# A change to a kernel

A Trainium2 kernel in Tile. Each change is traced through the code before it is run; then its result is given, and at the end why.

## The inputs

From the reference program:

~~~python
D_MODEL = 1024
BATCH = 1
SEQ = 256
DEPTH = 1
N_HEADS = 8
HEAD_DIM = D_MODEL // N_HEADS
ATTN_WIDTH = N_HEADS * HEAD_DIM
CONV_WIDTH = D_MODEL
CONV_KERNEL = 31
MOBA_BLOCK = 256
MOBA_TOPK = 3
Q_CHUNK = 64
D_FF = -(-8 * D_MODEL // (3 * 256)) * 256
EPS = 1e-6
IN_SPLITS = (CONV_WIDTH, CONV_WIDTH, ATTN_WIDTH, ATTN_WIDTH, ATTN_WIDTH, D_MODEL, D_MODEL)
IN_WIDTH = sum(IN_SPLITS)
kernel_name = 'hybrid_conformer_conv_moba_swiglu'
_first_inputs = setup_inputs
_narrow_inputs = setup_inputs
_drawn_inputs = setup_inputs
def setup_inputs(seed: int = 0) -> dict:
    key = jax.random.key(seed)
    ks = jax.random.split(key, 20)
    f32 = jnp.float32
    def nrm(k, shape, fan_in):
        return jax.random.normal(k, shape, f32) * (fan_in ** -0.5)
    def gain(k, shape):
        return 1.0 + 0.01 * jax.random.normal(k, shape, f32)
    def bias(k, shape):
        return 0.01 * jax.random.normal(k, shape, f32)
    return {
        'x': jax.random.normal(ks[0], (BATCH, SEQ, D_MODEL), f32),
        'norm1_g': gain(ks[1], (DEPTH, D_MODEL)),
        'w_in': nrm(ks[2], (DEPTH, D_MODEL, IN_WIDTH), D_MODEL),
        'dw_w': nrm(ks[3], (DEPTH, CONV_KERNEL, CONV_WIDTH), CONV_KERNEL),
        'dw_b': bias(ks[4], (DEPTH, CONV_WIDTH)),
        'conv_ln_g': gain(ks[5], (DEPTH, CONV_WIDTH)),
        'conv_ln_b': bias(ks[6], (DEPTH, CONV_WIDTH)),
        'w_conv_out': nrm(ks[7], (DEPTH, CONV_WIDTH, D_MODEL), CONV_WIDTH),
        'q_norm_g': gain(ks[8], (DEPTH, HEAD_DIM)),
        'k_norm_g': gain(ks[9], (DEPTH, HEAD_DIM)),
        'w_attn_out': nrm(ks[10], (DEPTH, ATTN_WIDTH, D_MODEL), ATTN_WIDTH),
        'w_out': nrm(ks[11], (DEPTH, D_MODEL, D_MODEL), D_MODEL),
        'norm2_g': gain(ks[12], (DEPTH, D_MODEL)),
        'w_ffn_gate': nrm(ks[13], (DEPTH, D_MODEL, D_FF), D_MODEL),
        'w_ffn_up': nrm(ks[14], (DEPTH, D_MODEL, D_FF), D_MODEL),
        'w_ffn_down': nrm(ks[15], (DEPTH, D_FF, D_MODEL), D_FF),
    }
def setup_inputs(seed=0):
    import zlib
    import numpy as np
    out = dict(_first_inputs(seed))
    spreads = {}
    factors = {'norm1_g': 8.0,
     'dw_b': 7.615,
     'conv_ln_g': 8.0,
     'conv_ln_b': 8.0,
     'q_norm_g': 8.0,
     'k_norm_g': 8.0,
     'norm2_g': 8.0}
    for name, (base, spread) in spreads.items():
        noise = np.random.default_rng([zlib.crc32(name.encode()), seed]).standard_normal(out[name].shape)
        drawn = base * np.exp(spread * noise) if base else spread * noise
        out[name] = __import__('jax').numpy.asarray(drawn.astype(out[name].dtype))
    for name, factor in factors.items():
        out[name] = (out[name] * factor).astype(out[name].dtype)
    return out
def setup_inputs(seed=0):
    out = dict(_narrow_inputs(seed))
    wider = {'dw_b': 4.81, 'conv_ln_g': 7.59, 'conv_ln_b': 7.52, 'norm2_g': 4.64}
    for name, times in wider.items():
        mean = out[name].mean()
        out[name] = (mean + times * (out[name] - mean)).astype(out[name].dtype)
    return out
def setup_inputs(seed=0):
    import zlib
    import numpy as np
    out = dict(_drawn_inputs(seed))
    spreads = {}
    factors = {}
    for name, (base, spread) in spreads.items():
        noise = np.random.default_rng([zlib.crc32(name.encode()), seed]).standard_normal(out[name].shape)
        drawn = base * np.exp(spread * noise) if base else spread * noise
        out[name] = __import__('jax').numpy.asarray(drawn.astype(out[name].dtype))
    for name, factor in factors.items():
        out[name] = (out[name] * factor).astype(out[name].dtype)
    return out
~~~

## The kernel

This version passes the check below. Lines that stand in the diff are not repeated here, as marked.

~~~python
# ... lines 1 to 3 stand in the diff
from concourse import mybir
from concourse.masks import make_identity
# ... lines 6 to 11 stand in the diff
P = 128
D = 1024
S = 256
T = S // P
H = 8
KC = 31
FF = 2816
KD = D // P
KF = FF // P
CW = 512
G = 2
EPS = 1e-6
BIG = 1e30
N_DW = KD * KC
C_G1, C_DB, C_LG, C_LB, C_G2 = (N_DW + KD * i for i in range(5))
# ... lines 27 to 36 stand in the diff
    cst = ctx.enter_context(tc.tile_pool(name="cst", bufs=1))
    wp = ctx.enter_context(tc.tile_pool(name="wp", bufs=1))
    t8 = ctx.enter_context(tc.tile_pool(name="t8", bufs=2))
    sm = ctx.enter_context(tc.tile_pool(name="sm", bufs=2))
# ... lines 41 to 121 stand in the diff
                       allow_small_or_imprecise_dtypes=True)
# ... lines 123 to 348 stand in the diff
    from concourse.bass_utils import run_bass_kernel_spmd
    def cols(w):
        k, n = w.shape
        return w.reshape(k // (G * P), G, P, n // CW, CW).transpose(3, 0, 2, 1, 4)
    def vec(v):
        return v.reshape(-1, P).T
    i = {name: np.asarray(a) for name, a in inputs.items()}
    x = i["x"].reshape(S, D)
    gate, up = i["w_ffn_gate"][0], i["w_ffn_up"][0]
    gu = np.stack([gate.reshape(D, FF // 256, 256), up.reshape(D, FF // 256, 256)], axis=2).reshape(D, 2 * FF)
# ... lines 359 to 369 stand in the diff
        "w_gu": cols(gu),
        "w_dn": cols(i["w_ffn_down"][0]),
    }
    nc = bacc.Bacc("TRN2", target_bir_lowering=False, num_devices=1)
    feed, args = {}, []
    for name, a in arrays.items():
        a = np.ascontiguousarray(a)
        feed[f"in_{name}"] = a
        args.append(nc.dram_tensor(f"in_{name}", a.shape, mybir.dt.from_np(a.dtype), kind="ExternalInput").ap())
    o = nc.dram_tensor("out_0", (S, D), F32, kind="ExternalOutput").ap()
    with tile.TileContext(nc) as tc:
        hybrid_block(tc, *args, o)
    r = run_bass_kernel_spmd(nc, [feed], core_ids=[0])
    return r.results[0]["out_0"].reshape(1, S, D)
~~~

## The check

Each version is built for the chip and then run in the instruction-level simulator with its race detector on. The run must end, and the outputs must be finite and agree with the reference within bounds. A version can fail by a data race, a semaphore race, a deadlock, NaN or inf, wrong values, a read of memory that it has not written, or a refusal by the build. The simulator fills memory that was never written with NaN and refuses most reads of bytes that still belong to an earlier tile. Tile gives a tile its slot at its first write; tiles of one tag take their slots in the order in which the code first writes them, while other ready work may be reordered; a deadlock over slots is found when the kernel is built.

## Change 1, to the kernel above

~~~diff
--- before.py
+++ after.py
@@ -1,3 +1,4 @@
+from collections import defaultdict
 from contextlib import ExitStack
 import concourse.bass as bass
 import concourse.tile as tile
@@ -6,6 +7,7 @@
 from concourse._compat import with_exitstack
 F32 = mybir.dt.float32
 F32R = mybir.dt.float32r
+BF16 = mybir.dt.bfloat16
 AF = mybir.ActivationFunctionType
 ALU = mybir.AluOpType
 PSUM = bass.MemoryType.PSUM
@@ -27,10 +29,16 @@
 C_QG = N_DW + 5 * KD
 C_KG = C_QG + 1
 N_PAR = C_KG + 1
-RAW_BUFS = 6
-SPL_BUFS = 7
-DMA_AHEAD = 12
-SPLIT_AHEAD = 6
+RAW_BUFS = 5
+SPL_BUFS = 8
+AHEAD = 6
+TAPS = 5
+HEAD_STEP = 3
+WARM = 8
+class Chunk:
+    def __init__(self, name, w, lhs, nk, done):
+        self.name, self.w, self.lhs, self.nk, self.done = name, w, lhs, nk, done
+        self.acc = None
 @with_exitstack
 def hybrid_block(ctx: ExitStack, tc: tile.TileContext, x, xT, par, w_in, w_co, w_ao, w_o, w_gu, w_dn, out):
     nc = tc.nc
@@ -41,81 +49,63 @@
     ps = ctx.enter_context(tc.tile_pool(name="ps", bufs=1, space=PSUM))
     early = ctx.enter_context(ExitStack())
     ea = early.enter_context(tc.tile_pool(name="ea", bufs=1))
-    pieces = []
-    for w, order, nk in (
-        (w_in, (2, 0, 3, 1, 4, 6, 8, 5, 7, 9, 10, 11, 12, 13), KD),
-        (w_ao, (0, 1), KD),
-        (w_co, (0, 1), KD),
-        (w_o, (0, 1), KD),
-        (w_gu, range(FF // 256), KD),
-        (w_dn, (0, 1), KF),
-    ):
-        for c in order:
-            pieces += [w[c, g] for g in range(nk // G)]
+    ctx.enter_context(tc.manual_schedule())
+    def bank(name, *shape):
+        return ps.tile([P, *shape], F32, tag="tr", bufs=4, name=name)
+    slots = []
+    jobs, late = defaultdict(list), defaultdict(list)
+    def add(*chunks):
+        n = chunks[0].nk // G
+        parts = [range(n)] if len(chunks) == 1 else [range(n // 2), range(n // 2, n)]
+        for part in parts:
+            for c in chunks:
+                slots.extend((c, g) for g in part)
     raw, hi, lo = {}, {}, {}
-    at = {"dma": 0, "split": 0, "use": 0}
+    at = {"dma": 0, "split": 0}
     def stream_dma(upto):
-        while at["dma"] < min(upto, len(pieces)):
+        while at["dma"] < min(upto, len(slots)):
             i = at["dma"]
+            c, g = slots[i]
             raw[i] = wp.tile([P, G, CW], F32, tag="raw", bufs=RAW_BUFS, name=f"raw{i}")
-            nc.sync.dma_start(raw[i], pieces[i])
+            nc.sync.dma_start(raw[i], c.w[g])
             at["dma"] += 1
     def stream_split(upto):
-        while at["split"] < min(upto, len(pieces)):
+        while at["split"] < min(upto, len(slots)):
             i = at["split"]
-            stream_dma(i + 1)
             hi[i] = wp.tile([P, G, CW], F32R, tag="whi", bufs=SPL_BUFS, name=f"whi{i}")
             lo[i] = wp.tile([P, G, CW], F32R, tag="wlo", bufs=SPL_BUFS, name=f"wlo{i}")
             r = raw.pop(i)
             nc.scalar.copy(hi[i], r)
             nc.vector.tensor_sub(lo[i], r, hi[i].bitcast(F32))
             at["split"] += 1
-    side = []
-    def drain(n):
-        for _ in range(min(n, len(side))):
-            side.pop(0)()
-    def chunk(lhs, nk, per_piece=0, t_outer=False):
-        xh, xl = lhs
-        acc = [ps.tile([P, CW], F32, tag="mm", bufs=4, name=f"mm{at['use']}_{t}") for t in range(T)]
-        n = nk // G
-        first = at["use"]
-        mine = []
-        for g in range(n):
-            i = first + g
-            stream_dma(i + DMA_AHEAD)
-            stream_split(i + SPLIT_AHEAD)
-            if not t_outer:
-                for j in range(G):
-                    k = g * G + j
-                    for t in range(T):
-                        mm(acc[t], xh, xl, i, j, k, t, nk)
-                hi.pop(i), lo.pop(i)
-            drain(per_piece)
-        at["use"] += n
-        return acc
-    def mm(a, xh, xl, i, j, k, t, nk):
-        tok = slice(t * P, (t + 1) * P)
-        nc.tensor.matmul(a, xh[:, k, tok], hi[i][:, j, :], start=(k == 0), stop=False)
-        nc.tensor.matmul(a, xh[:, k, tok], lo[i][:, j, :], start=False, stop=False)
-        nc.tensor.matmul(a, xl[:, k, tok], hi[i][:, j, :], start=False, stop=(k == nk - 1))
     def pair(name):
         return (
             t8.tile([P, KD, S], F32R, tag="t8h", name=name + "h"),
             t8.tile([P, KD, S], F32R, tag="t8l", name=name + "l"),
         )
+    def mm3(c, i, g, t):
+        xh, xl = c.lhs()
+        tok = slice(t * P, (t + 1) * P)
+        for j in range(G):
+            k = g * G + j
+            nc.tensor.matmul(c.acc[t], xh[:, k, tok], hi[i][:, j, :], start=(k == 0), stop=False)
+            nc.tensor.matmul(c.acc[t], xh[:, k, tok], lo[i][:, j, :], start=False, stop=False)
+            nc.tensor.matmul(c.acc[t], xl[:, k, tok], hi[i][:, j, :], start=False, stop=(k == c.nk - 1))
     prm = cst.tile([P, N_PAR], F32, name="prm")
     nc.scalar.dma_start(prm, par)
     xt = ea.tile([P, KD, S], F32, tag="vs", name="xt")
-    nc.sync.dma_start(xt[:, 0:2, :], xT[:, 0:2, :])
-    stream_dma(1)
-    nc.sync.dma_start(xt[:, 2:8, :], xT[:, 2:8, :])
-    stream_dma(5)
     xs = cst.tile([P, T, D], F32, name="xs")
-    nc.scalar.dma_start(xs, x.rearrange("(t p) d -> p t d", p=P))
+    warm = cst.tile([P, CW], BF16, name="warm")
+    nc.vector.memset(warm, 0.0)
+    wps = bank("wps", CW)
+    for _ in range(WARM):
+        nc.tensor.matmul(wps, warm[:, :P], warm, start=True, stop=True)
     ident = cst.tile([P, P], F32, name="ident")
     make_identity(nc, ident)
     mhalf = cst.tile([P, 8], F32, name="mhalf")
     nc.gpsimd.memset(mhalf, -0.5)
+    aT = ea.tile([P, KD, KC - 1 + S], F32, tag="aT", name="aT")
+    nc.gpsimd.memset(aT[:, :, : KC - 1], 0.0)
     dist = cst.tile([P, 3, P], F32, name="dist")
     for b, base in ((0, 0), (1, -P), (2, 0)):
         nc.gpsimd.iota(dist[:, b, :], pattern=[[1, P]], base=base, channel_multiplier=-1,
@@ -123,226 +113,373 @@
     for b in (0, 2):
         nc.gpsimd.affine_select(out=dist[:, b, :], in_=dist[:, b, :], compare_op=ALU.is_ge, fill=-BIG,
                                 base=0, pattern=[[-1, P]], channel_multiplier=1)
-    aT = ea.tile([P, KD, KC - 1 + S], F32, tag="aT", name="aT")
-    nc.gpsimd.memset(aT[:, :, : KC - 1], 0.0)
-    gqs = cst.tile([P, 1], F32, name="gqs")
-    nc.vector.tensor_scalar_mul(gqs, prm[:, C_QG : C_QG + 1], float(P) ** -0.5)
     def rsqrt_mean(o, ss, n, width):
         nc.vector.tensor_scalar(o, ss, 1.0 / n, EPS, op0=ALU.mult, op1=ALU.add)
         nc.gpsimd.tensor_tensor(o, o, mhalf[:, :width], op=ALU.pow)
-    xg = pair("xg")
-    for k in range(KD):
-        g = prm[:, C_G1 + k : C_G1 + k + 1]
-        nc.scalar.activation(xg[0][:, k, :], xt[:, k, :], AF.Copy, scale=g)
-        nc.vector.scalar_tensor_tensor(xg[1][:, k, :], xt[:, k, :], g, xg[0][:, k, :].bitcast(F32),
-                                       op0=ALU.mult, op1=ALU.subtract)
-        if k == 1:
-            stream_split(2)
-    junk = wp.tile([P, D], F32, tag="junk", name="junk")
-    ss = sm.tile([P, T], F32, name="ss")
-    for t in range(T):
-        nc.scalar.activation(junk, xs[:, t, :], AF.Square, accum_out=ss[:, t : t + 1])
+    xg, aoT, yT, mT, hT = {}, {}, {}, {}, {}
     rstd = cst.tile([P, T], F32, name="rstd")
-    rsqrt_mean(rstd, ss, D, T)
+    rhalf = cst.tile([P, T], F32, name="rhalf")
+    rstd2 = cst.tile([P, T], F32, name="rstd2")
+    gqs = cst.tile([P, 1], F32, name="gqs")
     def r1(t):
         return rstd[:, t : t + 1]
-    cacc = ea.tile([P, KD, S], F32, tag="cacc", name="cacc")
+    cacc = {}
+    yt = {}
+    bst = sm.tile([P, T, 4, 6], F32, bufs=1, name="bst")
+    mv = sm.tile([P, T, 2], F32, bufs=1, name="mv")
+    lr = sm.tile([P, T], F32, bufs=1, name="lr")
+    taps = []
     def conv_tap(j, k):
         w = prm[:, j * KC + k : j * KC + k + 1]
         src = aT[:, j, k : k + S]
+        if j not in cacc:
+            both = ea.tile([P, 2, S], F32, tag="cacc", bufs=2, name=f"cacc{j}")
+            cacc[j], cacc[j + 1] = both[:, 0, :], both[:, 1, :]
         if k == 0:
-            nc.vector.tensor_scalar(cacc[:, j, :], src, w, prm[:, C_DB + j : C_DB + j + 1],
+            nc.vector.tensor_scalar(cacc[j], src, w, prm[:, C_DB + j : C_DB + j + 1],
                                     op0=ALU.mult, op1=ALU.add)
         else:
-            nc.vector.scalar_tensor_tensor(cacc[:, j, :], src, w, cacc[:, j, :], op0=ALU.mult, op1=ALU.add)
-    def conv_block(b, gate, up):
+            nc.vector.scalar_tensor_tensor(cacc[j], src, w, cacc[j], op0=ALU.mult, op1=ALU.add)
+    def run_taps(slot, n):
+        for _ in range(min(n, len(taps))):
+            p, k, j = taps.pop(0)
+            conv_tap(2 * p + j, k)
+            if k == KC - 1 and j == 1:
+                jobs[slot + 1].append(lambda: norm_stats(p))
+                if p == KD // 2 - 1:
+                    late[slot + 1].append(norm_scale)
+                    jobs[slot + 2].append(lambda: norm_back(0))
+                    jobs[slot + 3].append(lambda: norm_back(1))
+    def conv_done(p):
+        def done(slot, acc):
+            a = {}
+            def gate():
+                for t in range(T):
+                    sg = sm.tile([P, 256], F32, tag="e0", name=f"csg{p}{t}")
+                    nc.scalar.activation(sg, acc[t][:, :256], AF.Sigmoid, scale=r1(t))
+                    a[t] = sm.tile([P, 256], F32, tag="e1", name=f"ca{p}{t}")
+                    nc.vector.scalar_tensor_tensor(a[t], acc[t][:, 256:], r1(t), sg, op0=ALU.mult, op1=ALU.mult)
+            def turn():
+                tr = bank(f"atr{p}", 2, S)
+                for j in range(2):
+                    for t in range(T):
+                        nc.tensor.transpose(tr[:, j, t * P : (t + 1) * P], a[t][:, j * P : (j + 1) * P], ident)
+                nc.scalar.copy(aT[:, 2 * p : 2 * p + 2, KC - 1 :], tr)
+                taps.extend((p, k, j) for k in range(KC) for j in range(2))
+            jobs[slot + 1].append(gate)
+            jobs[slot + 2].append(turn)
+        return done
+    def norm_stats(p):
+        if not yt:
+            yt[0] = ea.tile([P, T, D], F32, tag="yt", name="yt")
+        tr = bank(f"ytr{p}", T, 256)
         for t in range(T):
-            sg = sm.tile([P, CW], F32, tag="e0", name=f"csg{b}{t}")
-            nc.scalar.activation(sg, gate[t], AF.Sigmoid, scale=r1(t))
-            a = sm.tile([P, CW], F32, tag="e1", name=f"ca{b}{t}")
-            nc.vector.scalar_tensor_tensor(a, up[t], r1(t), sg, op0=ALU.mult, op1=ALU.mult)
-            tr = ps.tile([P, 4, P], F32, tag="tr", bufs=2, name=f"atr{b}{t}")
-            for j in range(4):
-                nc.tensor.transpose(tr[:, j, :], a[:, j * P : (j + 1) * P], ident)
-            o = KC - 1 + t * P
-            nc.scalar.copy(aT[:, 4 * b : 4 * b + 4, o : o + P], tr)
-        for j0 in (0, 2):
-            for k in range(KC):
-                for j in (j0, j0 + 1):
-                    side.append(lambda j=4 * b + j, k=k: conv_tap(j, k))
+            for j in range(2):
+                nc.tensor.transpose(tr[:, t, j * P : (j + 1) * P], cacc[2 * p + j][:, t * P : (t + 1) * P], ident)
+        nc.scalar.copy(yt[0][:, :, p * 256 : (p + 1) * 256], tr)
+        for t in range(T):
+            nc.vector.bn_stats(bst[:, t, p, :], tr[:, t, :])
+    def norm_scale():
+        for t in range(T):
+            nc.vector.bn_aggr(mv[:, t, :], bst[:, t])
+        nc.vector.tensor_scalar_add(lr, mv[:, :, 1], EPS)
+        nc.gpsimd.tensor_tensor(lr, lr, mhalf[:, :T], op=ALU.pow)
+        for t in range(T):
+            nc.vector.tensor_scalar(yt[0][:, t, :], yt[0][:, t, :], mv[:, t, 0:1], lr[:, t : t + 1],
+                                    op0=ALU.subtract, op1=ALU.mult)
+    def norm_back(half):
+        if not yT:
+            yT[0] = pair("y")
+        yh, yl = yT[0]
+        for k2 in (4 * half, 4 * half + 2):
+            tr = bank(f"yb{k2}", 2, S)
+            sl = sm.tile([P, 2, S], F32, tag="u", name=f"sl{k2}")
+            for j in range(2):
+                k = k2 + j
+                for t in range(T):
+                    nc.tensor.transpose(tr[:, j, t * P : (t + 1) * P], yt[0][:, t, k * P : (k + 1) * P], ident)
+                nc.scalar.activation(sl[:, j, :], tr[:, j, :], AF.Silu, bias=prm[:, C_LB + k : C_LB + k + 1],
+                                     scale=prm[:, C_LG + k : C_LG + k + 1])
+            nc.scalar.copy(yh[:, k2 : k2 + 2, :], sl)
+            nc.vector.tensor_sub(yl[:, k2 : k2 + 2, :], sl, yh[:, k2 : k2 + 2, :].bitcast(F32))
+    vs = {}
+    qk = {}
+    def normed(name, b):
+        def done(slot, acc):
+            st = {}
+            def squares():
+                sq = st["sq"] = sm.tile([P, T, 4], F32, tag="sq", name="sq")
+                for t in range(T):
+                    for h in range(4):
+                        junk = sm.tile([P, P], F32, tag="junk", name="junk")
+                        nc.scalar.activation(junk, acc[t][:, h * P : (h + 1) * P], AF.Square, scale=r1(t),
+                                             accum_out=sq[:, t, h : h + 1])
+            def root():
+                m = st["m"] = sm.tile([P, T, 4], F32, tag="m", name="m")
+                rsqrt_mean(m.rearrange("p t h -> p (t h)"), st["sq"].rearrange("p t h -> p (t h)"), P, 8)
+                for t in range(T):
+                    nc.vector.tensor_scalar_mul(m[:, t, :], m[:, t, :], r1(t))
+            def scale():
+                o = qk[name, b] = ea.tile([P, T, CW], F32, tag=name, name=f"{name}{b}")
+                for h in range(4):
+                    for t in range(T):
+                        nc.scalar.activation(o[:, t, h * P : (h + 1) * P], acc[t][:, h * P : (h + 1) * P], AF.Copy,
+                                             scale=st["m"][:, t, h : h + 1])
+            jobs[slot + 1].append(squares)
+            late[slot + 1].append(root)
+            jobs[slot + 2].append(scale)
+        return done
+    def v_done(b):
+        def done(slot, acc):
+            def evac():
+                if not vs:
+                    vs[0] = ea.tile([P, T, D], F32, tag="vs", name="vs")
+                for t in range(T):
+                    nc.scalar.activation(vs[0][:, t, b * CW : (b + 1) * CW], acc[t], AF.Copy, scale=r1(t))
+            jobs[slot + 1].append(evac)
+            for i in range(4):
+                head(slot + 1 + HEAD_STEP * i, 4 * b + i)
+        return done
+    def head(slot, h):
+        hs = slice((h % 4) * P, (h % 4 + 1) * P)
+        vh = slice(h * P, (h + 1) * P)
+        halves = ((0, slice(0, 1)), (1, slice(1, 3)))
+        s = {}
+        def turn():
+            tq = bank(f"tq{h}", 4, P)
+            for i, n in enumerate("qk"):
+                for t in range(T):
+                    nc.tensor.transpose(tq[:, 2 * i + t, :], qk[n, h // 4][:, t, hs], ident)
+            s["q"] = sm.tile([P, S], F32, tag="qT", name=f"qT{h}")
+            s["k"] = sm.tile([P, S], F32, tag="kT", name=f"kT{h}")
+            nc.scalar.activation(s["q"], tq[:, 0:2, :], AF.Copy, scale=gqs)
+            nc.scalar.activation(s["k"], tq[:, 2:4, :], AF.Copy, scale=prm[:, C_KG : C_KG + 1])
+            s["bias"] = sm.tile([P, 3, P], F32, tag="bias", name=f"bias{h}")
+            nc.scalar.mul(s["bias"], dist, 2.0 ** (-8.0 * (h + 1) / H))
+        def score():
+            s["sc"] = bank(f"sc{h}", 4, P)
+            nc.tensor.matmul(s["sc"][:, 0, :], s["q"][:, :P], s["k"][:, :P], start=True, stop=True)
+            nc.tensor.matmul(s["sc"][:, 1:3, :], s["q"][:, P:], s["k"], start=True, stop=True)
+        def soft():
+            sx = s["bias"]
+            p = s["p"] = sm.tile([P, 3, P], F32, tag="p", name=f"p{h}")
+            nmx = sm.tile([P, T], F32, tag="nmx", name=f"nmx{h}")
+            den = sm.tile([P, T], F32, tag="den", name=f"den{h}")
+            for t, b in halves:
+                nc.vector.tensor_tensor_reduce(sx[:, b, :], s["sc"][:, b, :], s["bias"][:, b, :], scale=-1.0,
+                                               scalar=3.0e38, op0=ALU.add, op1=ALU.min, accum_out=nmx[:, t : t + 1])
+            for t, b in halves:
+                nc.scalar.activation(p[:, b, :], sx[:, b, :], AF.Exp, bias=nmx[:, t : t + 1], scale=-1.0,
+                                     accum_out=den[:, t : t + 1])
+            s["den"] = den
+        def divide():
+            nc.vector.reciprocal(s["den"], s["den"])
+            for t, b in halves:
+                nc.scalar.activation(s["p"][:, b, :], s["p"][:, b, :], AF.Copy, scale=s["den"][:, t : t + 1])
+        def turn_p():
+            tp = bank(f"tp{h}", 4, P)
+            for i in range(3):
+                nc.tensor.transpose(tp[:, i, :], s["p"][:, i, :], ident)
+            s["pT"] = sm.tile([P, 3, P], F32, tag="pT", name=f"pT{h}")
+            nc.scalar.copy(s["pT"], tp[:, 0:3, :])
+        def values():
+            if not aoT:
+                aoT[0] = pair("ao")
+            pv = bank(f"pv{h}", S)
+            nc.tensor.matmul(pv, vs[0][:, 0, vh], s["pT"][:, 0:2, :], start=True, stop=False)
+            nc.tensor.matmul(pv[:, P:], vs[0][:, 1, vh], s["pT"][:, 2, :], start=False, stop=True)
+            nc.scalar.copy(aoT[0][0][:, h, :], pv)
+            s["pv"] = pv
+        def rest():
+            nc.vector.tensor_sub(aoT[0][1][:, h, :], s["pv"], aoT[0][0][:, h, :].bitcast(F32))
+        jobs[slot].append(turn)
+        jobs[slot + 1].append(score)
+        late[slot + 1].append(soft)
+        late[slot + 2].append(divide)
+        jobs[slot + 3].append(turn_p)
+        jobs[slot + 4].append(values)
+        late[slot + 4].append(rest)
+    sgs = ea.tile([P, 2, T, D], F32, tag="sgs", name="sgs")
+    mg = sgs[:, 1]
+    def gate_done(i, b):
+        def done(slot, acc):
+            def evac():
+                for t in range(T):
+                    nc.scalar.activation(sgs[:, i, t, b * CW : (b + 1) * CW], acc[t], AF.Tanh,
+                                         scale=rhalf[:, t : t + 1])
+            jobs[slot + 1].append(evac)
+        return done
+    def attn_done(b):
+        cols = slice(b * CW, (b + 1) * CW)
+        def done(slot, acc):
+            def evac():
+                for t in range(T):
+                    nc.vector.scalar_tensor_tensor(mg[:, t, cols], mg[:, t, cols], 1.0, acc[t],
+                                                   op0=ALU.add, op1=ALU.mult)
+            late[slot + 1].append(evac)
+        return done
+    def merge_done(b):
+        cols = slice(b * CW, (b + 1) * CW)
+        def done(slot, acc):
+            def evac():
+                for t in range(T):
+                    u = sm.tile([P, CW], F32, tag="u", name=f"u{b}{t}")
+                    nc.vector.scalar_tensor_tensor(u, sgs[:, 0, t, cols], 1.0, acc[t], op0=ALU.add, op1=ALU.mult)
+                    nc.vector.tensor_add(mg[:, t, cols], mg[:, t, cols], u)
+            def turn():
+                if not mT:
+                    mT[0] = pair("m")
+                mh, ml = mT[0]
+                for k2 in (4 * b, 4 * b + 2):
+                    tr = bank(f"mtr{k2}", 2, S)
+                    for j in range(2):
+                        for t in range(T):
+                            nc.tensor.transpose(tr[:, j, t * P : (t + 1) * P],
+                                                mg[:, t, (k2 + j) * P : (k2 + j + 1) * P], ident)
+                    nc.scalar.activation(mh[:, k2 : k2 + 2, :], tr, AF.Copy, scale=0.5)
+                    nc.vector.scalar_tensor_tensor(ml[:, k2 : k2 + 2, :], tr, 0.5, mh[:, k2 : k2 + 2, :].bitcast(F32),
+                                                   op0=ALU.mult, op1=ALU.subtract)
+            jobs[slot + 1].append(evac)
+            jobs[slot + 3].append(turn)
+        return done
+    s2 = sm.tile([P, T, 2], F32, bufs=1, name="s2")
+    def out_done(b):
+        cols = slice(b * CW, (b + 1) * CW)
+        def done(slot, acc):
+            def evac():
+                for t in range(T):
+                    nc.vector.tensor_add(xs[:, t, cols], xs[:, t, cols], acc[t])
+            def turn():
+                if not hT:
+                    hT[0] = pair("h")
+                hh, hl = hT[0]
+                for k2 in (4 * b, 4 * b + 2):
+                    tr = bank(f"htr{k2}", 2, S)
+                    for j in range(2):
+                        k = k2 + j
+                        g = prm[:, C_G2 + k : C_G2 + k + 1]
+                        for t in range(T):
+                            nc.tensor.transpose(tr[:, j, t * P : (t + 1) * P], xs[:, t, k * P : (k + 1) * P], ident)
+                        nc.scalar.activation(hh[:, k, :], tr[:, j, :], AF.Copy, scale=g)
+                        nc.vector.scalar_tensor_tensor(hl[:, k, :], tr[:, j, :], g, hh[:, k, :].bitcast(F32),
+                                                       op0=ALU.mult, op1=ALU.subtract)
+            def squares():
+                for t in range(T):
+                    junk = sm.tile([P, CW], F32, tag="u", name="junk2")
+                    nc.scalar.activation(junk, xs[:, t, cols], AF.Square, accum_out=s2[:, t, b : b + 1])
+                if b:
+                    nc.vector.tensor_add(rstd2, s2[:, :, 0], s2[:, :, 1])
+                    rsqrt_mean(rstd2, rstd2, D, T)
+            jobs[slot + 1].append(evac)
+            jobs[slot + 2].append(turn)
+            late[slot + 2].append(squares)
+        return done
+    ff = {}
+    def ffn_done(c):
+        def done(slot, acc):
+            f = {}
+            def gate():
+                for t in range(T):
+                    r = rstd2[:, t : t + 1]
+                    sg = sm.tile([P, 256], F32, tag="e0", name=f"fs{c}{t}")
+                    nc.scalar.activation(sg, acc[t][:, :256], AF.Silu, scale=r)
+                    f[t] = sm.tile([P, 256], F32, tag="e1", name=f"f{c}{t}")
+                    nc.vector.scalar_tensor_tensor(f[t], acc[t][:, 256:], r, sg, op0=ALU.mult, op1=ALU.mult)
+            def turn():
+                if not ff:
+                    early.close()
+                    late_pool = ctx.enter_context(tc.tile_pool(name="ff", bufs=1))
+                    ff[0] = (late_pool.tile([P, KF, S], F32R, name="fh"), late_pool.tile([P, KF, S], F32R, name="fl"))
+                fh, fl = ff[0]
+                k2 = slice(2 * c, 2 * c + 2)
+                tr = bank(f"ftr{c}", 2, S)
+                for j in range(2):
+                    for t in range(T):
+                        nc.tensor.transpose(tr[:, j, t * P : (t + 1) * P], f[t][:, j * P : (j + 1) * P], ident)
+                nc.scalar.copy(fh[:, k2, :], tr)
+                nc.vector.tensor_sub(fl[:, k2, :], tr, fh[:, k2, :].bitcast(F32))
+            jobs[slot + 1].append(gate)
+            jobs[slot + 2].append(turn)
+        return done
+    def store(b, t, acc, parts):
+        w = CW // parts
+        for i in range(parts):
+            cols = slice(b * CW + i * w, b * CW + (i + 1) * w)
+            o = sm.tile([P, w], F32, tag="u", name=f"o{b}{t}{i}")
+            nc.vector.tensor_add(o, acc[t][:, i * w : (i + 1) * w], xs[:, t, cols])
+            nc.sync.dma_start(out[t * P : (t + 1) * P, cols], o)
+    def down_done(b):
+        def done(slot, acc):
+            if b == 0:
+                late[slot + 1].append(lambda: [store(b, t, acc, 1) for t in range(T)])
+        return done
+    for p in range(KD // 2):
+        add(Chunk(f"conv{p}", w_in[p], lambda: xg[0], KD, conv_done(p)))
     for b in range(2):
-        gate = chunk(xg, KD, 4 if b else 0)
-        up = chunk(xg, KD, 4 if b else 0)
-        conv_block(b, gate, up)
-    vs = ea.tile([P, T, D], F32, tag="vs", name="vs")
-    aoT = pair("ao")
-    def normed(pt, name):
-        o = ea.tile([P, T, CW], F32, tag=name, name=name)
-        sq = sm.tile([P, T, 4], F32, tag="sq", name="sq")
-        for t in range(T):
-            for h in range(4):
-                nc.scalar.activation(junk[:, :P], pt[t][:, h * P : (h + 1) * P], AF.Square, scale=r1(t),
-                                     accum_out=sq[:, t, h : h + 1])
-        m = sm.tile([P, T, 4], F32, tag="m", name="m")
-        rsqrt_mean(m.rearrange("p t h -> p (t h)"), sq.rearrange("p t h -> p (t h)"), P, 8)
-        for t in range(T):
-            nc.vector.tensor_scalar_mul(m[:, t, :], m[:, t, :], r1(t))
-            nc.vector.tensor_tensor(o[:, t, :].rearrange("p (h d) -> p h d", h=4),
-                                    pt[t].rearrange("p (h d) -> p h d", h=4),
-                                    m[:, t, :, None].to_broadcast([P, 4, P]), op=ALU.mult)
-        return o
-    def head(h, qn, kn):
-        hs = slice((h % 4) * P, (h % 4 + 1) * P)
-        bias = sm.tile([P, 3, P], F32, tag="bias", name=f"bias{h}")
-        nc.scalar.mul(bias, dist, 2.0 ** (-8.0 * (h + 1) / H))
-        tq = ps.tile([P, 4, P], F32, tag="tr", bufs=2, name=f"tq{h}")
-        for i, src in enumerate((qn, kn)):
-            for t in range(T):
-                nc.tensor.transpose(tq[:, 2 * i + t, :], src[:, t, hs], ident)
-        qT = sm.tile([P, S], F32, tag="qT", name=f"qT{h}")
-        kT = sm.tile([P, S], F32, tag="kT", name=f"kT{h}")
-        nc.scalar.activation(qT, tq[:, 0:2, :], AF.Copy, scale=gqs)
-        nc.scalar.activation(kT, tq[:, 2:4, :], AF.Copy, scale=prm[:, C_KG : C_KG + 1])
-        sc = ps.tile([P, 4, P], F32, tag="at", bufs=2, name=f"sc{h}")
-        nc.tensor.matmul(sc[:, 0, :], qT[:, :P], kT[:, :P], start=True, stop=True)
-        nc.tensor.matmul(sc[:, 1:3, :], qT[:, P:], kT, start=True, stop=True)
-        s = sm.tile([P, 3, P], F32, tag="s", name=f"s{h}")
-        p = sm.tile([P, 3, P], F32, tag="p", name=f"p{h}")
-        nmx = sm.tile([P, T], F32, tag="nmx", name=f"nmx{h}")
-        den = sm.tile([P, T], F32, tag="den", name=f"den{h}")
-        for t, b in ((0, slice(0, 1)), (1, slice(1, 3))):
-            nc.vector.tensor_tensor_reduce(s[:, b, :], sc[:, b, :], bias[:, b, :], scale=-1.0, scalar=3.0e38,
-                                           op0=ALU.add, op1=ALU.min, accum_out=nmx[:, t : t + 1])
-            nc.scalar.activation(p[:, b, :], s[:, b, :], AF.Exp, bias=nmx[:, t : t + 1], scale=-1.0,
-                                 accum_out=den[:, t : t + 1])
-        nc.vector.reciprocal(den, den)
-        for t, b in ((0, slice(0, 1)), (1, slice(1, 3))):
-            nc.vector.tensor_scalar_mul(p[:, b, :], p[:, b, :], den[:, t : t + 1])
-        tp = ps.tile([P, 4, P], F32, tag="tr", bufs=2, name=f"tp{h}")
-        for i in range(3):
-            nc.tensor.transpose(tp[:, i, :], p[:, i, :], ident)
-        pT = sm.tile([P, 3, P], F32, tag="pT", name=f"pT{h}")
-        nc.scalar.copy(pT, tp[:, 0:3, :])
-        pv = ps.tile([P, S], F32, tag="at", bufs=2, name=f"pv{h}")
-        vh = slice(h * P, (h + 1) * P)
-        nc.tensor.matmul(pv, vs[:, 0, vh], pT[:, 0:2, :], start=True, stop=False)
-        nc.tensor.matmul(pv[:, P:], vs[:, 1, vh], pT[:, 2, :], start=False, stop=True)
-        nc.scalar.copy(aoT[0][:, h, :], pv)
-        nc.vector.tensor_sub(aoT[1][:, h, :], pv, aoT[0][:, h, :].bitcast(F32))
-    for b in range(2):
-        qn = normed(chunk(xg, KD, 5), "qn")
-        kn = normed(chunk(xg, KD, 5), "kn")
-        v = chunk(xg, KD, 5)
-        for t in range(T):
-            nc.scalar.activation(vs[:, t, b * CW : (b + 1) * CW], v[t], AF.Copy, scale=r1(t))
-        for h in range(4 * b, 4 * b + 4):
-            head(h, qn, kn)
-    sgs = ea.tile([P, 2, T, D], F32, tag="sgs", name="sgs")
+        add(Chunk(f"q{b}", w_in[4 + b], lambda: xg[0], KD, normed("q", b)))
+        add(Chunk(f"k{b}", w_in[6 + b], lambda: xg[0], KD, normed("k", b)))
+        add(Chunk(f"v{b}", w_in[8 + b], lambda: xg[0], KD, v_done(b)))
     for i in range(2):
         for b in range(2):
-            a = chunk(xg, KD, 5)
+            add(Chunk(f"g{i}{b}", w_in[10 + 2 * i + b], lambda: xg[0], KD, gate_done(i, b)))
+    for b in range(2):
+        add(Chunk(f"ao{b}", w_ao[b], lambda: aoT[0], KD, attn_done(b)))
+    add(*(Chunk(f"co{b}", w_co[b], lambda: yT[0], KD, merge_done(b)) for b in range(2)))
+    add(*(Chunk(f"wo{b}", w_o[b], lambda: mT[0], KD, out_done(b)) for b in range(2)))
+    ffn = [Chunk(f"gu{c}", w_gu[c], lambda: hT[0], KD, ffn_done(c)) for c in range(FF // 256)]
+    add(*ffn[:2])
+    for c in ffn[2:]:
+        add(c)
+    for b in range(2):
+        add(Chunk(f"dn{b}", w_dn[b], lambda: ff[0], KF, down_done(b)))
+    xg[0] = pair("xg")
+    for q in range(4):
+        nc.sync.dma_start(xt[:, 2 * q : 2 * q + 2, :], xT[:, 2 * q : 2 * q + 2, :])
+        stream_dma(q + 1)
+    nc.sync.dma_start(xs, x.rearrange("(t p) d -> p t d", p=P))
+    stream_dma(AHEAD)
+    for q in range(4):
+        for k in (2 * q, 2 * q + 1):
+            g = prm[:, C_G1 + k : C_G1 + k + 1]
+            nc.scalar.activation(xg[0][0][:, k, :], xt[:, k, :], AF.Copy, scale=g)
+            nc.vector.scalar_tensor_tensor(xg[0][1][:, k, :], xt[:, k, :], g, xg[0][0][:, k, :].bitcast(F32),
+                                           op0=ALU.mult, op1=ALU.subtract)
+        stream_split(q + 1)
+    def first_norm():
+        ss = sm.tile([P, T, 2], F32, bufs=1, name="ss")
+        for t in range(T):
+            for b in range(2):
+                junk = sm.tile([P, CW], F32, tag="u", name="junk1")
+                nc.scalar.activation(junk, xs[:, t, b * CW : (b + 1) * CW], AF.Square, accum_out=ss[:, t, b : b + 1])
+        nc.vector.tensor_add(rstd, ss[:, :, 0], ss[:, :, 1])
+        rsqrt_mean(rstd, rstd, D, T)
+        nc.vector.tensor_scalar_mul(rhalf, rstd, 0.5)
+        nc.vector.tensor_scalar_mul(gqs, prm[:, C_QG : C_QG + 1], float(P) ** -0.5)
+    late[1].append(first_norm)
+    n = len(slots)
+    tail = 3
+    for slot, (c, g) in enumerate(slots):
+        for job in jobs.pop(slot, ()):
+            job()
+        if g == 0:
+            c.acc = [ps.tile([P, CW], F32, tag="mm", bufs=4, name=f"{c.name}_{t}") for t in range(T)]
+        if slot < n - tail:
             for t in range(T):
-                nc.scalar.activation(sgs[:, i, t, b * CW : (b + 1) * CW], a[t], AF.Sigmoid, scale=r1(t))
-    mg = sgs[:, 1]
-    for b in range(2):
-        a = chunk(aoT, KD, 5)
-        cols = slice(b * CW, (b + 1) * CW)
-        for t in range(T):
-            nc.vector.tensor_mul(mg[:, t, cols], a[t], mg[:, t, cols])
-    drain(len(side))
-    yt = ea.tile([P, T, D], F32, tag="vs", name="yt")
-    mv = sm.tile([P, T, 2], F32, name="mv")
-    lr = sm.tile([P, T], F32, name="lr")
-    for t in range(T):
-        st = sm.tile([P, 2, 6], F32, tag="st", name=f"st{t}")
-        for b in range(2):
-            tr = ps.tile([P, 4, P], F32, tag="tr", bufs=2, name=f"ytr{b}{t}")
-            for j in range(4):
-                nc.tensor.transpose(tr[:, j, :], cacc[:, 4 * b + j, t * P : (t + 1) * P], ident)
-            cols = slice(b * CW, (b + 1) * CW)
-            nc.scalar.copy(yt[:, t, cols], tr.rearrange("p j c -> p (j c)"))
-            nc.vector.bn_stats(st[:, b, :], tr.rearrange("p j c -> p (j c)"))
-        nc.vector.bn_aggr(mv[:, t, :], st)
-        rsqrt_mean(lr[:, t : t + 1], mv[:, t, 1:2], 1, 1)
-        nc.vector.tensor_scalar(yt[:, t, :], yt[:, t, :], mv[:, t, 0:1], lr[:, t : t + 1],
-                                op0=ALU.subtract, op1=ALU.mult)
-    yT = pair("y")
-    for k2 in range(0, KD, 2):
-        tr = ps.tile([P, 2, S], F32, tag="tr", bufs=2, name=f"yb{k2}")
-        sl = sm.tile([P, 2, S], F32, tag="e0", name=f"sl{k2}")
-        for j in range(2):
-            k = k2 + j
+                mm3(c, slot, g, t)
+        elif slot == n - 1:
             for t in range(T):
-                nc.tensor.transpose(tr[:, j, t * P : (t + 1) * P], yt[:, t, k * P : (k + 1) * P], ident)
-            nc.scalar.activation(sl[:, j, :], tr[:, j, :], AF.Silu, bias=prm[:, C_LB + k : C_LB + k + 1],
-                                 scale=prm[:, C_LG + k : C_LG + k + 1])
-        nc.vector.tensor_copy(yT[0][:, k2 : k2 + 2, :], sl)
-        nc.vector.tensor_sub(yT[1][:, k2 : k2 + 2, :], sl, yT[0][:, k2 : k2 + 2, :].bitcast(F32))
-    mT = None
-    for b in range(2):
-        a = chunk(yT, KD)
-        if mT is None:
-            mT = pair("m")
-        cols = slice(b * CW, (b + 1) * CW)
-        for t in range(T):
-            u = sm.tile([P, CW], F32, tag="e1", name=f"u{b}{t}")
-            nc.vector.tensor_mul(u, a[t], sgs[:, 0, t, cols])
-            nc.vector.tensor_add(mg[:, t, cols], mg[:, t, cols], u)
-        for k2 in range(4 * b, 4 * b + 4, 2):
-            tr = ps.tile([P, 2, S], F32, tag="tr", bufs=2, name=f"mtr{k2}")
-            for j in range(2):
-                for t in range(T):
-                    nc.tensor.transpose(tr[:, j, t * P : (t + 1) * P], mg[:, t, (k2 + j) * P : (k2 + j + 1) * P],
-                                        ident)
-            nc.scalar.copy(mT[0][:, k2 : k2 + 2, :], tr)
-            nc.vector.tensor_sub(mT[1][:, k2 : k2 + 2, :], tr, mT[0][:, k2 : k2 + 2, :].bitcast(F32))
-    hT = None
-    s2 = sm.tile([P, T, 2], F32, name="s2")
-    for b in range(2):
-        a = chunk(mT, KD)
-        if hT is None:
-            hT = pair("h")
-        cols = slice(b * CW, (b + 1) * CW)
-        for t in range(T):
-            nc.vector.tensor_add(xs[:, t, cols], xs[:, t, cols], a[t])
-        for k in range(4 * b, 4 * b + 4):
-            g = prm[:, C_G2 + k : C_G2 + k + 1]
-            tr = ps.tile([P, 2, P], F32, tag="tr", bufs=2, name=f"htr{k}")
-            for t in range(T):
-                nc.tensor.transpose(tr[:, t, :], xs[:, t, k * P : (k + 1) * P], ident)
-            trf = tr.rearrange("p t c -> p (t c)")
-            nc.scalar.activation(hT[0][:, k, :], trf, AF.Copy, scale=g)
-            nc.vector.scalar_tensor_tensor(hT[1][:, k, :], trf, g, hT[0][:, k, :].bitcast(F32),
-                                           op0=ALU.mult, op1=ALU.subtract)
-        for t in range(T):
-            nc.scalar.activation(junk[:, :CW], xs[:, t, cols], AF.Square, accum_out=s2[:, t, b : b + 1])
-    rstd2 = cst.tile([P, T], F32, name="rstd2")
-    nc.vector.tensor_add(rstd2, s2[:, :, 0], s2[:, :, 1])
-    rsqrt_mean(rstd2, rstd2, D, T)
-    early.close()
-    late = ctx.enter_context(tc.tile_pool(name="late", bufs=1))
-    fh = late.tile([P, KF, S], F32R, name="fh")
-    fl = late.tile([P, KF, S], F32R, name="fl")
-    for c in range(FF // 256):
-        a = chunk(hT, KD)
-        tr = ps.tile([P, 2, S], F32, tag="tr", bufs=2, name=f"ftr{c}")
-        for t in range(T):
-            r = rstd2[:, t : t + 1]
-            sg = sm.tile([P, 256], F32, tag="e0", name=f"fs{c}{t}")
-            nc.scalar.activation(sg, a[t][:, :256], AF.Silu, scale=r)
-            f = sm.tile([P, 256], F32, tag="e1", name=f"f{c}{t}")
-            nc.vector.scalar_tensor_tensor(f, a[t][:, 256:], r, sg, op0=ALU.mult, op1=ALU.mult)
-            for j in range(2):
-                nc.tensor.transpose(tr[:, j, t * P : (t + 1) * P], f[:, j * P : (j + 1) * P], ident)
-        nc.scalar.copy(fh[:, 2 * c : 2 * c + 2, :], tr)
-        nc.vector.tensor_sub(fl[:, 2 * c : 2 * c + 2, :], tr, fh[:, 2 * c : 2 * c + 2, :].bitcast(F32))
-    for b in range(2):
-        a = chunk((fh, fl), KF)
-        cols = slice(b * CW, (b + 1) * CW)
-        for t in range(T):
-            o = sm.tile([P, CW], F32, tag="e1", name=f"o{b}{t}")
-            nc.vector.tensor_add(o, a[t], xs[:, t, cols])
-            nc.sync.dma_start(out[t * P : (t + 1) * P, cols], o)
+                for i in range(tail):
+                    mm3(c, n - tail + i, g - tail + 1 + i, t)
+                store(1, t, c.acc, 2)
+        stream_dma(slot + AHEAD + RAW_BUFS)
+        stream_split(slot + AHEAD)
+        run_taps(slot, TAPS - 3)
+        for job in late.pop(slot, ()):
+            job()
+        run_taps(slot, 3)
+        if g == c.nk // G - 1:
+            c.done(slot, c.acc)
+    assert not taps and not jobs and not late
 def kernel(**inputs):
     import numpy as np
     import concourse.bacc as bacc
@@ -359,11 +496,15 @@
     dw = i["dw_w"][0].reshape(KC, KD, P).transpose(2, 1, 0).reshape(P, N_DW)
     par = np.concatenate([dw] + [vec(i[n][0]) for n in (
         "norm1_g", "dw_b", "conv_ln_g", "conv_ln_b", "norm2_g", "q_norm_g", "k_norm_g")], axis=1)
+    w_in = i["w_in"][0]
+    cu, cg = (w_in[:, j * D : (j + 1) * D].reshape(D, KD // 2, 256) for j in range(2))
+    conv = np.stack([cg, cu], axis=2).reshape(D, 2 * D)
+    w_in = np.concatenate([conv, w_in[:, 2 * D :]], axis=1)
     arrays = {
         "x": x,
         "xT": x.T.reshape(KD, P, S).transpose(1, 0, 2),
         "par": par,
-        "w_in": cols(i["w_in"][0]),
+        "w_in": cols(w_in),
         "w_co": cols(i["w_conv_out"][0]),
         "w_ao": cols(i["w_attn_out"][0]),
         "w_o": cols(i["w_out"][0]),
~~~

### Trace

1. The diff, hunk by hunk.
- Imports and constants: `BF16`; `RAW_BUFS` 6→5, `SPL_BUFS` 7→8, `AHEAD = 6`, `TAPS = 5`, `HEAD_STEP = 3`, class `Chunk`.
- Streaming: `slots` replaces `pieces`; `tc.manual_schedule()` is entered; `bank()` takes PSUM tag "tr", bufs 4.
- Setup: `warm` (bf16) and eight warm-up matmuls into `wps`; `aT` memset moves up.
- Conv: `cacc` becomes two-buffered pair tiles; taps are queued and run five a slot; `norm_stats`, `norm_scale`, `norm_back` are deferred through `jobs` and `late`.
- Attention: `normed` writes ea tags "q" and "k"; `head` is spread over five slots.
- Gates and merges: Tanh with `rhalf`; accumulators are evacuated in jobs.
- FFN, store, main loop: `early.close()` inside a job, last three slots reordered, one loop over slots.
- Host: conv columns of `w_in` are interleaved as gate, up.

2. Space. cst: 1184+8192+1024+512+32+1536+128 = 12608 bytes. wp: 5·4096 + 16·4096 = 86016. t8: 4·8192 = 32768. sm: e0, e1, u 8192; sq, m 128; junk 1024; qT, kT 4096; bias, p, pT 9216; nmx, den 128; the single ones 320: 23104. ea: vs 8192, aT 9152, cacc 4096, yt 8192, q and k 8192, sgs 16384: 54208. Total 208704 bytes. The Trainium skill's SBUF page gives about 208 KiB usable, so it fits by about 4,100. The late pool needs 45056, less than the ea space that it replaces. PSUM: 4 "mm" plus 4 "tr" banks make eight, exactly the eight banks there are.

3. Slot numbers. A chunk with `nk = 8` has 4 slots. conv0 to conv3 take 0–15, q0 16–19, k0 20–23, v0 24–27, q1 28–31, k1 32–35, v1 36–39.

4. Weight ring. `stream_split(slot + AHEAD)` at slot s splits up to s+5 after the matmuls of s; six pieces live at most out of eight bufs. `stream_dma(slot + 11)` starts up to piece s+10, before `stream_split` frees raw pieces up to s+5; a load's wait for a raw slot sits on the sync queue, with the splits on other engines. At the start, `stream_dma(6)` puts raw5 sixth into five bufs, and the splits of pieces 0 to 3 follow. No cycle appears here.

5. Does conv's accumulator come free in time? conv0 is done at slot 3, `gate` runs at 4, `turn` at 5; the third chunk needs those banks at slot 8. With two tiles a chunk and four bufs, that closes. `e0` and `e1` have two bufs each and are read one slot later, before the next gate at slot 8.

6. The tap loop: `for _ in ...: p, k, j = taps.pop(0)` and `jobs[slot + 1].append(lambda: norm_stats(p))`. The lambda takes `p` when it is called, and `p` is one variable per `run_taps` call. Does the call pop past the last tap of a pair? Each pair has 62 taps, queued at slots 5, 9, 13, 17. Calls take 2 then 3 from slot 5. Pair 0: tap 62 ends the 2-call of slot 17, so `p` stays 0. Pair 1: tap 124; at slot 29 the 2-call reaches 122 and the 3-call takes 123, 124, 125. Tap 125 is (2, 0, 0), so the lambda runs `norm_stats(2)` at slot 30.

7. Consequence of step 6: `cacc[5]` is `both[:, 1, :]` of a tile of which only `cacc[4]` has had tap 0. The transposes at slot 30 read bytes of the half that this tile has not written, still pair 0's. Also `bst[:, :, 1]` is never written, yet `bn_aggr` reads it. The read of `bst` fails in the simulator, if the build gets that far.

8. The "q" and "k" tiles: `ea.tile([P, T, CW], F32, tag=name, ...)` in `ea`, `bufs=1`. One slot serves q0 and q1. q0: done at 19, `scale` at 21. q1: done at 31, squares at 32, `jobs[slot + 2].append(scale)` at slot 33; this is q1's first write.

9. When is q0 last read? v0 is done at 27, and `head(slot + 1 + HEAD_STEP * i, 4 * b + i)` puts heads 0 to 3 at slots 28, 31, 34, 37. Their `turn` does `nc.tensor.transpose(tq[:, 2 * i + t, :], qk[n, h // 4][:, t, hs], ident)`. Heads 2 and 3 read q0 at 34 and 37, after q1's first write at 33.

10. Can engines get round that? q1's `nc.scalar.activation(o[...])` on ScalarE at job 33 needs q0's slot, released after head 3's transposes at 37. TensorE reaches 37 only past head 1's `turn_p` at 34, which reads `s["p"]` as scaled by `divide`, `late[33]`, also on ScalarE and behind the job of 33. With the written order kept on ScalarE by `tc.manual_schedule()`, `divide` cannot pass the blocked activation. The cycle is ScalarE scale, TensorE head 3, TensorE `turn_p`, ScalarE `divide`, held in this order by `tc.manual_schedule()`.

11. Would reordering have saved it? If other ready work could be hoisted past q1's scale, heads 2 and 3 might run first, and step 7 would then be met. The context manager's name says that the written order is kept; its body is not printed.

12. The k side: k1's `scale` is `jobs[37]`; head 3's turn was appended to that list at slot 27, ahead of it, so k0's last reads come before k1's write. Only q is out of order.

13. Remaining places: `vs` reuses xt's slot after all its reads at the start. `warm` is written by memset before the matmuls. Tanh with `scale=rhalf` plus 1.0 is twice the sigmoid, and `scale=0.5` in `merge_done` restores it. The host's gate, up order matches `acc[:, :256]` and `acc[:, 256:]`.

14. Weighing. Two faults stand: the slot cycle on "q" and the late-bound `p`. The cycle is found when the kernel is built, before any simulated read, so it is expected first; the unwritten read of `bst[:, :, 1]` is the runner-up if the scheduler reorders. Forecast: deadlock.

Verdict before the run: it deadlocks (chance of passing: 3 in 100).

### Result

The version deadlocked.

~~~text
DeadlockException: Deadlock detected!
Tile raw43_1189 (needed by I-1190, InstDMACopy from kernel.py::70) is waiting for a slot of tag 'raw' of pool 'wp' (bufs=5); all of that tag's slots are held by raw38_985, raw39_1011, raw40_1050, raw41_1093, raw42_1144.
Tile q1_1168 (needed by I-1169, InstActivation from kernel.py::226) is waiting for a slot of tag 'q' of pool 'ea' (bufs=1); all of that tag's slots are held by q0_754.
If the tiles on a line above must be live at the same time, raise bufs= for their tag or give some of them another tag.
  line 521, in kernel: with tile.TileContext(nc) as tc:
~~~

## Trying a fix

Steps 8 to 10 found it: `q1_1168` wants tag 'q' (bufs=1), held by `q0_754` for heads 2 and 3; `raw43_1189` queues behind. Tag "q" needs a second slot. Step 6's late-bound `p` also needs binding, and `warm` can lend bytes by sharing "yt".

~~~diff
--- before.py
+++ after.py
@@ -96,5 +96,5 @@
     xt = ea.tile([P, KD, S], F32, tag="vs", name="xt")
     xs = cst.tile([P, T, D], F32, name="xs")
-    warm = cst.tile([P, CW], BF16, name="warm")
+    warm = ea.tile([P, CW], BF16, tag="yt", name="warm")
     nc.vector.memset(warm, 0.0)
     wps = bank("wps", CW)
@@ -146,5 +146,5 @@
             conv_tap(2 * p + j, k)
             if k == KC - 1 and j == 1:
-                jobs[slot + 1].append(lambda: norm_stats(p))
+                jobs[slot + 1].append(lambda p=p: norm_stats(p))
                 if p == KD // 2 - 1:
                     late[slot + 1].append(norm_scale)
@@ -221,5 +221,5 @@
                     nc.vector.tensor_scalar_mul(m[:, t, :], m[:, t, :], r1(t))
             def scale():
-                o = qk[name, b] = ea.tile([P, T, CW], F32, tag=name, name=f"{name}{b}")
+                o = qk[name, b] = ea.tile([P, T, CW], F32, tag=name, bufs=2 if name == "q" else 1, name=f"{name}{b}")
                 for h in range(4):
                     for t in range(T):
~~~

q1's scale at slot 33 no longer waits for head 3 at 37, so the split of raw38 can free raw43's slot. Pair 1's statistics now read pair 1. Space is 208704 + 4096 - 1024 = 211776 bytes, about 1,000 under about 212,800. `yt` is first written at slot 18, after the warm-up matmuls. The later tags were recounted without finding another cycle; tight space and values not reached before remain the risks. Chance of passing: 83 in 100.

The patched version passed the check.

The run confirms the patch as a whole: it builds and passes the simulator's check, though it was not run on a chip. It cures the q cycle without added order; it gives up 4096 bytes for a second q tile and the separate slot of `warm`. The `p=p` binding also puts pair 2's statistics right, not pair 1's alone. Neither that hunk nor the move of `warm` was tested alone.

## Why change 1 failed

The rule comes from the message: a tag's next tile waits until a slot's holder is released, so with one buffer every read of the old tile must be issued before the first write of the new one. In the passing kernel, each `b` called all four `head`s before the next `normed`, so the shared tag was harmless.

The second fault has its own rule: a lambda reads an enclosing variable when it is called, and `run_taps` may pop another pair first.

On a chip. The build stops while the instructions are being ordered, so no program exists and nothing reaches a chip.

The trace in hindsight. The forecast was right. Steps 8 to 10 decided it. One detail of step 5 is false: `sg`, in tag `e0`, is read within the same `gate` job, and only the `e1` tile is read one slot later; the conclusion of the step still holds. The close of step 4 holds for the ring alone. Step 10's claim of a kept order rested on the name of `tc.manual_schedule()`, whose body is not printed; the message fits it. The late-bound `p` of step 6 stands in the code (the calls recount as `norm_stats` for 0, 2, 3, 3), but the failing build stopped before the instructions that it gives could be simulated; the patched version binds it with `lambda p=p`. The 208704 bytes recount correctly, and the patched version's 211776 were accepted by the build.

To carry over. When jobs that were inline are spread over later slots, list for each one-buffer tag the slot of the last read of one tile and the slot of the first write of the next, and check that every such read is issued first.
